# A change to a kernel

A Trainium2 kernel in Tile. Each change is traced through the code before it is run; then its result is given, and at the end why.

## The inputs

From the reference program:

~~~python
D_MODEL = 2048
BATCH = 1
SEQ = 512
DEPTH = 1
POOL_WINDOWS = (2, 4, 8, 16)
POOL_GROUPS = 4
POOL_GROUP_DIM = D_MODEL // 16
POOL_WIDTH = POOL_GROUPS * POOL_GROUP_DIM
GDN_HEAD_DIM = 128
GDN_HEADS = (3 * D_MODEL // 8) // GDN_HEAD_DIM
GDN_WIDTH = GDN_HEADS * GDN_HEAD_DIM
GDN_CONV = 4
GDN_CHUNK = 64
LRU_BLOCK_DIM = 128
LRU_WIDTH = D_MODEL - POOL_WIDTH - GDN_WIDTH
LRU_BLOCKS = LRU_WIDTH // LRU_BLOCK_DIM
LRU_CONV = 4
LRU_C = 8.0
IN_SIZES = (POOL_WIDTH, GDN_WIDTH, GDN_WIDTH, GDN_WIDTH, GDN_WIDTH, GDN_HEADS, GDN_HEADS, LRU_WIDTH, LRU_WIDTH)
IN_COLS = POOL_WIDTH + 4 * GDN_WIDTH + 2 * GDN_HEADS + 2 * LRU_WIDTH
D_FF = 3 * D_MODEL
FFN_CONV = 3
EPS = 1e-6
kernel_name = 'hymba_pool_gdn_rglru_convffn'
_drawn_inputs = setup_inputs
def setup_inputs(seed: int = 0) -> dict:
    key = jax.random.key(seed)
    ks = jax.random.split(key, 24)
    f32 = jnp.float32
    L = DEPTH
    nrm = lambda k, shape, sc: jax.random.normal(k, shape, f32) * sc
    gain = lambda k, shape: 1.0 + 0.02 * jax.random.normal(k, shape, f32)
    dt = jnp.exp(jax.random.uniform(ks[8], (L, GDN_HEADS), f32, np.log(1e-3), np.log(1e-1)))
    a0 = jax.random.uniform(ks[17], (L, LRU_WIDTH), f32, 0.9, 0.999) ** (1.0 / LRU_C)
    return {
        'x': nrm(ks[0], (BATCH, SEQ, D_MODEL), 1.0),
        'norm1_w': gain(ks[1], (L, D_MODEL)),
        'w_in': nrm(ks[2], (L, D_MODEL, IN_COLS), D_MODEL ** -0.5),
        'pool_w': nrm(ks[3], (L, POOL_GROUPS, POOL_GROUP_DIM, POOL_GROUP_DIM), POOL_GROUP_DIM ** -0.5),
        'pool_b': nrm(ks[4], (L, POOL_GROUPS, POOL_GROUP_DIM), 0.01),
        'pool_scale': 0.5 + 0.05 * jax.random.normal(ks[5], (L, POOL_WIDTH), f32),
        'gdn_conv_w': nrm(ks[6], (L, GDN_CONV, 3 * GDN_WIDTH), GDN_CONV ** -0.5),
        'gdn_a_log': jnp.log(jax.random.uniform(ks[7], (L, GDN_HEADS), f32, 1.0, 16.0)),
        'gdn_dt_bias': dt + jnp.log(-jnp.expm1(-dt)),
        'gdn_norm_w': gain(ks[9], (L, GDN_HEAD_DIM)),
        'lru_conv_w': nrm(ks[10], (L, LRU_CONV, LRU_WIDTH), LRU_CONV ** -0.5),
        'lru_conv_b': nrm(ks[11], (L, LRU_WIDTH), 0.01),
        'lru_wa': nrm(ks[12], (L, LRU_BLOCKS, LRU_BLOCK_DIM, LRU_BLOCK_DIM), LRU_BLOCK_DIM ** -0.5),
        'lru_ba': nrm(ks[13], (L, LRU_WIDTH), 0.01),
        'lru_wx': nrm(ks[14], (L, LRU_BLOCKS, LRU_BLOCK_DIM, LRU_BLOCK_DIM), LRU_BLOCK_DIM ** -0.5),
        'lru_bx': nrm(ks[15], (L, LRU_WIDTH), 0.01),
        'lru_lambda': jnp.log(a0 / (1.0 - a0)),
        'w_out': nrm(ks[16], (L, D_MODEL, D_MODEL), D_MODEL ** -0.5),
        'norm2_w': gain(ks[18], (L, D_MODEL)),
        'ffn_up': nrm(ks[19], (L, D_MODEL, 2 * D_FF), D_MODEL ** -0.5),
        'ffn_conv_w': nrm(ks[20], (L, FFN_CONV, D_FF), FFN_CONV ** -0.5),
        'ffn_down': nrm(ks[21], (L, D_FF, D_MODEL), D_FF ** -0.5),
        'final_norm_w': gain(ks[22], (D_MODEL,)),
    }
def setup_inputs(seed=0):
    import zlib
    import numpy as np
    out = dict(_drawn_inputs(seed))
    spreads = {}
    factors = {'norm1_w': 3.662,
     'pool_b': 64.0,
     'gdn_norm_w': 6.837,
     'lru_conv_b': 2.936,
     'lru_ba': 64.0,
     'lru_bx': 64.0,
     'norm2_w': 11.508,
     'final_norm_w': 7.944,
     'pool_scale': 6.437}
    for name, (base, spread) in spreads.items():
        noise = np.random.default_rng([zlib.crc32(name.encode()), seed]).standard_normal(out[name].shape)
        drawn = base * np.exp(spread * noise) if base else spread * noise
        out[name] = __import__('jax').numpy.asarray(drawn.astype(out[name].dtype))
    for name, factor in factors.items():
        out[name] = (out[name] * factor).astype(out[name].dtype)
    return out
~~~

## The kernel

This version passes the check below.

~~~python
from contextlib import ExitStack
import numpy as np
import concourse.bass as bass
import concourse.tile as tile
from concourse import mybir
F32 = mybir.dt.float32
F32R = mybir.dt.float32r
I32 = mybir.dt.int32
AF = mybir.ActivationFunctionType
ALU = mybir.AluOpType
AX = mybir.AxisListType
PSUM = bass.MemoryType.PSUM
DRAM = bass.MemoryType.DRAM
P = 128
S = 512
D = 2048
KT = D // P
NC = S // P
H = 6
NB = 6
NG = 4
WINS = (2, 4, 8, 16)
NFF = 48
EPS = 1e-6
NT = 11
NW = 4
_W = [("gcw", 72), ("lcw", 24), ("lcb", 6), ("lba", 6), ("lbx", 6), ("lam", 6), ("pb", 4), ("psc", 4),
      ("gnw", 1), ("fcw", 144), ("n1", 16), ("n2", 16), ("nf", 16)]
COL = {}
_o = 0
for _n, _w in _W:
    COL[_n] = _o
    _o += _w
NPRM = _o
U0, Q0, K0, V0, Z0, A0, XR0, GR0 = 0, 512, 1280, 2048, 2816, 3584, 3596, 4364
COL0 = {"u": U0, "q": Q0, "k": K0, "v": V0, "z": Z0, "xr": XR0, "gr": GR0}
ORDER = []
for _p in (0, 2, 4):
    ORDER += [("k", _p), ("k", _p + 1), ("q", _p), ("q", _p + 1), ("xr", _p), ("gr", _p),
              ("v", _p), ("v", _p + 1), ("xr", _p + 1), ("gr", _p + 1)]
ORDER += [("z", _h) for _h in range(H)] + [("u", _g) for _g in range(NG)]
UNITS = [(_k, _i, COL0[_k] + P * _i) for _k, _i in ORDER]
NU = len(UNITS)
KORDER = [4 + i for i in range(12)] + [0, 1, 2, 3]
G = 2
T_R, T_S, T_T, T_L = 0.216, 0.218, 0.109, 0.858
INV_WAIT = 14.0
DOWN_GAP = 1.2
ND = 4
MANUAL = {mybir.EngineType.PE}
def bc(ap, n):
    return ap.unsqueeze(2).broadcast_to([ap.shape[0], ap.shape[1], n])
class Body:
    def __init__(self, tc, io):
        self.tc, self.nc, self.io = tc, tc.nc, io
        self.now, self.cos, self.polling = 0.0, [], False
    def spawn(self, gen):
        self.cos.append([self.now, gen])
        self.poll()
    def poll(self):
        if self.polling:
            return
        self.polling = True
        for co in list(self.cos):
            if co[0] <= self.now and co in self.cos:
                try:
                    d = next(co[1])
                    co[0] = self.now + d
                except StopIteration:
                    self.cos.remove(co)
        self.polling = False
    def step(self, dt):
        self.now += dt
        self.poll()
    def ensure(self, cond):
        while not cond():
            self.now = max(self.now, min(c[0] for c in self.cos))
            self.poll()
    def mm_s(self, out, lhsT, rhs):
        self.nc.tensor.matmul(out, lhsT, rhs, start=True, stop=True)
        self.now += T_S
    def tr_s(self, out, in_):
        self.nc.tensor.transpose(out, in_, self.ident)
        self.now += T_T
    def rsqrt(self, out, a, tag, n, iters=3):
        nc = self.nc
        y = self.sm.tile([P, n], F32, tag=f"rs_y{n}", name=f"{tag}_y", bufs=3)
        t = self.sm.tile([P, n], F32, tag=f"rs_t{n}", name=f"{tag}_t", bufs=3)
        nc.vector.tensor_scalar(t.bitcast(I32), a.bitcast(I32), 1, None, op0=ALU.logical_shift_right)
        nc.vector.tensor_scalar(y.bitcast(I32), t.bitcast(I32), -1, 0x5F3759DF, op0=ALU.mult, op1=ALU.add)
        for i in range(iters):
            nc.vector.scalar_tensor_tensor(out=t, in0=y, scalar=-0.5, in1=y, op0=ALU.mult, op1=ALU.mult)
            nc.vector.tensor_tensor(out=t, in0=t, in1=a, op=ALU.mult)
            nc.vector.scalar_tensor_tensor(out=out if i == iters - 1 else y, in0=t, scalar=1.5, in1=y,
                                           op0=ALU.add, op1=ALU.mult)
    def softplus(self, pool, out, x, n, tag, sign=1.0):
        nc = self.nc
        ab = pool.tile([P, n], F32, tag=f"{tag}a", name=f"{tag}_abs")
        u = pool.tile([P, n], F32, tag=f"{tag}u", name=f"{tag}_u")
        s = pool.tile([P, n], F32, tag=f"{tag}s", name=f"{tag}_s")
        z = pool.tile([P, n], F32, tag=f"{tag}z", name=f"{tag}_z")
        nc.vector.tensor_scalar(ab, x, -1.0, None, op0=ALU.mult)
        nc.vector.tensor_tensor(out=u, in0=ab, in1=x, op=ALU.min)
        nc.scalar.activation(u, u, AF.Exp)
        nc.vector.tensor_scalar(s, u, 2.0, None, op0=ALU.add)
        nc.vector.reciprocal(s, s)
        nc.vector.tensor_tensor(out=s, in0=s, in1=u, op=ALU.mult)
        nc.vector.tensor_tensor(out=z, in0=s, in1=s, op=ALU.mult)
        nc.vector.memset(u, 1.0 / 17.0)
        for k in (15, 13, 11, 9, 7, 5, 3, 1):
            nc.vector.tensor_tensor(out=u, in0=u, in1=z, op=ALU.mult)
            nc.vector.tensor_scalar(u, u, 1.0 / k, None, op0=ALU.add)
        nc.vector.tensor_tensor(out=u, in0=u, in1=s, op=ALU.mult)
        nc.vector.tensor_scalar(ab, x, sign, 0.0, op0=ALU.mult, op1=ALU.max)
        nc.vector.scalar_tensor_tensor(out=out, in0=u, scalar=2.0, in1=ab, op0=ALU.mult, op1=ALU.add)
    def token_rstd(self, ssum, pool, tag, out):
        nc = self.nc
        n = ssum.shape[1] // P
        pt = self.aux.tile([P, S], F32, tag="aux", name=f"ps_{tag}")
        for c in range(n):
            nc.tensor.matmul(pt[:, c:c + 1], ssum[:, c * P:(c + 1) * P], self.ones[:, 0:1], start=True, stop=True)
            self.now += 0.43
        ms = pool.tile([P, n], F32, tag=f"ms{n}", name=f"ms_{tag}")
        nc.vector.tensor_scalar(ms, pt[:, 0:n], 1.0 / D, EPS, op0=ALU.mult, op1=ALU.add)
        rt = pool.tile([P, n], F32, tag=f"rt{n}", name=f"rt_{tag}")
        self.rsqrt(rt, ms, tag, n)
        yield 3.5
        ps = self.aux.tile([P, S], F32, tag="aux", name=f"{tag}_ps")
        for c in range(n):
            self.mm_s(ps[:, c * P:(c + 1) * P], rt[:, c:c + 1].broadcast_to([P, P]), self.ident)
        nc.scalar.copy(out=out, in_=ps[:, 0:n * P])
        self.rtok = rt
    def prep(self, src, name, pre="w"):
        nc = self.nc
        raw = self.wp.tile([P, 1024], F32, tag="raw", name=f"raw_{name}", bufs=3)
        nc.sync.dma_start(out=raw, in_=src)
        pool, n = (self.wp, NW) if pre == "w" else (self.wd, ND)
        hi = pool.tile([P, 1024], F32R, tag=pre + "hi", name=f"hi_{name}", bufs=n)
        lo = pool.tile([P, 1024], F32R, tag=pre + "lo", name=f"lo_{name}", bufs=n)
        nc.scalar.copy(out=hi, in_=raw)
        nc.vector.tensor_tensor(out=lo, in0=raw, in1=hi.bitcast(F32), op=ALU.subtract)
        return hi, lo
    def prep_half(self, src, i, name):
        return self.prep(src[:, 8 * i:8 * i + 8, :].rearrange("p k c -> p (k c)"), f"{name}_{i}")
    def prep_unit(self, src, name):
        return [self.prep_half(src, i, name) for i in range(2)]
    def mm3(self, ps, hi, lo, sl, a, b, start, stop):
        nc = self.nc
        nc.tensor.matmul(ps, hi[:, sl], a, start=start, stop=False)
        nc.tensor.matmul(ps, hi[:, sl], b, start=False, stop=False)
        nc.tensor.matmul(ps, lo[:, sl], a, start=False, stop=stop)
    def gemm(self, units, ah, al, before=None):
        for kt in range(KT):
            if before is not None:
                before(kt)
            sl = slice((kt % 8) * P, (kt % 8) * P + P)
            for ps, wts in units:
                hi, lo = wts[kt // 8]
                self.mm3(ps, hi, lo, sl, ah[kt], al[kt], kt == 0, kt == KT - 1)
                self.step(3 * T_R)
    def prm(self, name, i=0):
        return self.prmt[:, COL[name] + i:COL[name] + i + 1]
    def square_into(self, ssum, x, pool, d, tag, bufs, eng):
        nc = self.nc
        if d == 0:
            nc.scalar.activation(ssum, x, AF.Square)
            return
        sq = pool.tile([P, ssum.shape[1]], F32, tag=tag, name=f"sq{d}", bufs=bufs)
        nc.scalar.activation(sq, x, AF.Square)
        eng.tensor_tensor(out=ssum, in0=ssum, in1=sq, op=ALU.add)
    def split(self, x, n, name, scale=None):
        nc = self.nc
        h = self.ap_.tile([P, S], F32R, tag=f"ah{n}", name=f"{name}h{n}")
        l = self.ap_.tile([P, S], F32R, tag=f"al{n}", name=f"{name}l{n}")
        if scale is None:
            nc.scalar.copy(out=h, in_=x)
            nc.vector.tensor_tensor(out=l, in0=x, in1=h.bitcast(F32), op=ALU.subtract)
        else:
            nc.scalar.activation(h, x, AF.Copy, scale=scale)
            nc.vector.scalar_tensor_tensor(out=l, in0=x, scalar=scale, in1=h.bitcast(F32),
                                           op0=ALU.mult, op1=ALU.subtract)
        return h, l
    def run(self):
        tc, nc, io = self.tc, self.nc, self.io
        with ExitStack() as ctx:
            pool = lambda name, **k: ctx.enter_context(tc.tile_pool(name=name, **k))
            self.cp = cp = pool("const", bufs=1)
            self.sm = pool("small", bufs=1)
            self.wp = pool("wts", bufs=1)
            self.ap_ = pool("acts", bufs=1)
            self.mm = pool("mm", bufs=4, space=PSUM)
            self.aux = pool("aux", bufs=4, space=PSUM)
            self.dr = pool("scratch", bufs=1, space=DRAM)
            ctx.enter_context(tc.manual_schedule(engines=MANUAL))
            self.prmt = cp.tile([P, NPRM], F32, name="prmt")
            cst = cp.tile([P, 4, P], F32, name="cst")
            self.ident, self.upper, self.mask, self.ones = (cst[:, i, :] for i in range(4))
            self.cst = cst
            self.in_phase()
            self.out_phase()
    def psum(self, name):
        return self.mm.tile([P, S], F32, tag="mm", name=name)
    def auxt(self, name):
        return self.aux.tile([P, NC, P], F32, tag="aux", name=name)
    def tmp(self, name, shape=None):
        return self.tp.tile(shape or [P, S], F32, tag="t", name=name, bufs=NT)
    def in_phase(self):
        tc, nc, io = self.tc, self.nc, self.io
        with ExitStack() as ctx:
            pool = lambda name, **k: ctx.enter_context(tc.tile_pool(name=name, **k))
            self.yp = pool("y", bufs=1)
            g1 = self.g1 = pool("g1", bufs=1)
            self.gp = pool("gp", bufs=1)
            self.tp = pool("tp", bufs=1)
            self.hd = {h: {} for h in range(H)}
            self.pr = {p: {} for p in range(H // 2)}
            self.lh, self.y = {}, {}
            self.gates_ready = False
            ah, al = [], []
            wts = {0: [], 1: []}
            wab = g1.tile([P, KT, 12], F32, name="wab")
            wab2 = [self.wp.tile([P, 8, P], F32R, tag="whi", name=f"wab2_{i}", bufs=NW) for i in range(2)]
            ssum = g1.tile([P, S], F32, name="ssum1")
            psab = self.psum("psab")
            first = [self.psum("ps_f0"), self.psum("ps_f1")]
            for t in wab2:
                nc.gpsimd.memset(t[:, :, 24:P].bitcast(F32), 0.0)
            def x_tile(kt):
                xr = self.tmp(f"xraw{kt}")
                nc.sync.dma_start(out=xr, in_=io["xT"][:, kt, :])
                if kt == 0:
                    nc.sync.dma_start(out=self.prmt, in_=io["prm"])
                    nc.sync.dma_start(out=wab, in_=io["w_ab"])
                    for i, t in enumerate(wab2):
                        nc.scalar.copy(out=t[:, :, 0:12], in_=wab[:, 8 * i:8 * i + 8, :])
                        nc.vector.tensor_tensor(out=t[:, :, 12:24], in0=wab[:, 8 * i:8 * i + 8, :],
                                                in1=t[:, :, 0:12].bitcast(F32), op=ALU.subtract)
                h, l = self.split(xr, kt, "x", self.prm("n1", kt))
                ah.append(h)
                al.append(l)
                self.square_into(ssum, xr, self.tp, kt, "t", NT, nc.gpsimd)
            x_tile(0)
            wts[0].append(self.prep_half(io["w_in"][0], 0, "in0"))
            x_tile(1)
            wts[1].append(self.prep_half(io["w_in"][1], 0, "in1"))
            for kt in range(KT):
                if kt + 2 < KT:
                    x_tile(kt + 2)
                if kt == 4:
                    wts[0].append(self.prep_half(io["w_in"][0], 1, "in0"))
                    wts[1].append(self.prep_half(io["w_in"][1], 1, "in1"))
                if kt == 12:
                    nc.sync.dma_start(out=self.cst, in_=io["cst"])
                for t, a in enumerate((ah, al)):
                    nc.tensor.matmul(psab, wab2[kt // 8][:, kt % 8, :], a[kt], start=kt == 0 and t == 0,
                                     stop=kt == KT - 1 and t == 1)
                sl = slice((kt % 8) * P, (kt % 8) * P + P)
                for u in range(2):
                    hi, lo = wts[u][kt // 8]
                    self.mm3(first[u], hi, lo, sl, ah[kt], al[kt], kt == 0, kt == KT - 1)
                self.step(8 * T_R)
            del wts[0], wts[1]
            wts[2] = self.prep_unit(io["w_in"][2], "in2")
            wts[3] = self.prep_unit(io["w_in"][3], "in3")
            self.rstd = g1.tile([P, S], F32, name="rstd1b")
            self.rcnt = g1.tile([P, NG, 16], F32, name="rcnt")
            nc.sync.dma_start(out=self.rcnt, in_=io["rcnt"])
            self.spawn(self.gdn_gates(ssum, psab))
            self.lru_consts()
            self.start(0, first[0])
            self.start(1, first[1])
            out_w = {}
            for n in range(2, NU):
                ps = self.psum(f"ps_u{n}")
                self.gemm([(ps, wts.pop(n))], ah, al)
                if n + 2 < NU:
                    wts[n + 2] = self.prep_unit(io["w_in"][n + 2], f"in{n + 2}")
                else:
                    out_w[n + 2 - NU] = [self.prep_half(io["w_out"][n + 2 - NU], 0, f"o{n + 2 - NU}")]
                self.start(n, ps)
            for d in range(2):
                out_w[d].append(self.prep_half(io["w_out"][d], 1, f"o{d}"))
            self.ah, self.al = [], []
            def take(kt):
                for n in range(len(self.ah), min(KT, kt + 3)):
                    k = KORDER[n]
                    if n > kt and k not in self.y:
                        break
                    self.ensure(lambda: k in self.y)
                    yk = self.y[k]
                    if k >= 10:
                        yk = self.tmp(f"yr{k}")
                        nc.sync.dma_start(out=yk, in_=self.y[k])
                    h, l = self.split(yk, n, "y")
                    self.ah.append(h)
                    self.al.append(l)
            self.first_out = [self.psum(f"ps_o{d}") for d in range(2)]
            self.gemm([(self.first_out[d], out_w[d]) for d in range(2)], self.ah, self.al, before=take)
            assert not self.cos
            self.out_w = [None, None] + [self.prep_unit(io["w_out"][d], f"o{d}") for d in (2, 3)]
    def start(self, n, ps):
        kind, i, _ = UNITS[n]
        if kind in ("k", "q", "v"):
            self.spawn(self.gdn_front(kind, i, ps))
            if kind == "k" and i % 2 == 1:
                self.spawn(self.gdn_pair(i // 2))
            if kind == "v":
                self.spawn(self.gdn_scan(i))
        elif kind == "xr":
            self.spawn(self.lru_front(i, ps))
        elif kind == "gr":
            self.spawn(self.lru_gate(i, ps))
        elif kind == "z":
            self.spawn(self.z_gate(i, ps))
        else:
            self.spawn(self.pool_mixer(i, ps))
    def evac(self, ps, name):
        x1 = self.tmp(f"x1_{name}")
        self.nc.vector.tensor_tensor(out=x1, in0=ps, in1=self.rstd, op=ALU.mult)
        return x1
    def conv(self, x1, out, wname, i, K, bias=None):
        nc = self.nc
        w = lambda k: self.prm(wname, i * K + k)
        if bias is None:
            nc.scalar.activation(out, x1, AF.Copy, scale=w(K - 1))
        else:
            nc.scalar.activation(out, x1, AF.Identity, bias=bias, scale=w(K - 1))
        for d in range(1, K):
            nc.vector.scalar_tensor_tensor(out=out[:, d:], in0=x1[:, :S - d], scalar=w(K - 1 - d), in1=out[:, d:],
                                           op0=ALU.mult, op1=ALU.add)
    def gdn_gates(self, ssum, psab):
        nc, g1, io = self.nc, self.g1, self.io
        n = NC * H
        sel = g1.tile([P, 12], F32, name="sel")
        nc.sync.dma_start(out=sel, in_=io["sel"])
        hb = g1.tile([P, 2, H], F32, name="hb")
        nc.sync.dma_start(out=hb, in_=io["hb"].broadcast_to([P, 2, H]))
        abT = self.tmp("abT")
        nc.scalar.copy(out=abT, in_=psab)
        yield 1.5
        yield from self.token_rstd(ssum, g1, "n1", self.rstd)
        self.norm_ready = True
        pst = self.aux.tile([P, S], F32, tag="aux", name="ps_ab")
        for c in range(NC):
            nc.tensor.matmul(pst[:, c * 12:(c + 1) * 12], abT[:, c * P:(c + 1) * P], sel, start=True, stop=True)
            self.now += 0.43
        ab = g1.tile([P, NC, 12], F32, name="ab")
        nc.vector.tensor_tensor(out=ab, in0=pst[:, :NC * 12].rearrange("p (c h) -> p c h", c=NC),
                                in1=bc(self.rtok, 12), op=ALU.mult)
        t3 = lambda nm: g1.tile([P, NC, H], F32, name=nm)
        f2 = lambda t: t.rearrange("p c h -> p (c h)")
        beta, g, x, ea = t3("beta"), t3("g"), t3("gx"), g1.tile([P, 1, H], F32, name="ea")
        nc.vector.tensor_tensor(out=x, in0=ab[:, :, 0:H], in1=hb[:, 1:2, :].broadcast_to([P, NC, H]), op=ALU.add)
        nc.scalar.activation(beta, ab[:, :, H:2 * H], AF.Sigmoid)
        nc.scalar.activation(ea, hb[:, 0:1, :], AF.Exp)
        self.softplus(g1, f2(g), f2(x), n, "spg")
        nc.vector.scalar_tensor_tensor(out=g, in0=g, scalar=-1.0, in1=ea.broadcast_to([P, NC, H]),
                                       op0=ALU.mult, op1=ALU.mult)
        yield 9.0
        psg = self.aux.tile([P, S], F32, tag="aux", name="ps_g")
        nc.tensor.matmul(psg[:, 0:n], self.upper, f2(g), start=True, stop=True)
        nc.tensor.matmul(psg[:, n:2 * n], self.ones, f2(g), start=True, stop=True)
        self.now += 0.9
        G = g1.tile([P, 2, NC, H], F32, name="G")
        nc.vector.tensor_copy(G.rearrange("p a c h -> p (a c h)"), psg[:, 0:2 * n])
        eG = g1.tile([P, 2, NC, H], F32, name="eG")
        nc.scalar.activation(eG.rearrange("p a c h -> p (a c h)"), G.rearrange("p a c h -> p (a c h)"), AF.Exp)
        eD = t3("eD")
        nc.vector.tensor_tensor(out=eD, in0=G[:, 1], in1=G[:, 0], op=ALU.subtract)
        nc.scalar.activation(f2(eD), f2(eD), AF.Exp)
        neG = t3("neG")
        nc.vector.tensor_scalar(f2(neG), eG[:, 0].rearrange("p c h -> p (c h)"), -1.0, None, op0=ALU.mult)
        self.gg, self.G, self.eGl, self.eG, self.neG, self.eD, self.beta = g, G[:, 0], eG[:, 1], eG[:, 0], neG, eD, beta
        self.gates_ready = True
    def wait(self, cond, d=0.7):
        while not cond():
            yield d
    def gdn_front(self, kind, h, ps):
        nc, gp = self.nc, self.gp
        blk = {"q": 0, "k": 6, "v": 12}[kind] + h
        hd = self.hd[h]
        yield from self.wait(lambda: hasattr(self, "norm_ready"))
        x1 = self.evac(ps, f"{kind}{h}")
        cv = self.tmp(f"cv_{kind}{h}")
        self.conv(x1, cv, "gcw", blk, 4)
        if kind == "v":
            t = self.tmp(f"vT{h}")
        else:
            t = gp.tile([P, S], F32, tag=f"{kind}T", name=f"{kind}T{h}", bufs=3 if kind == "q" else 2)
        nc.scalar.activation(t, cv, AF.Silu)
        yield 8.0
        yield from self.wait(lambda: self.gates_ready)
        tok = self.auxt(f"tok_{kind}{h}")
        for c in range(NC):
            self.tr_s(tok[:, c, :], t[:, c * P:(c + 1) * P])
        if kind == "v":
            bv = gp.tile([P, NC, P], F32, tag="bv", name=f"bv{h}", bufs=2)
            nc.vector.tensor_tensor(out=bv, in0=tok, in1=bc(self.beta[:, :, h], P), op=ALU.mult)
            hd["bv"] = bv
            return
        sq = self.tmp(f"sq_{kind}{h}", [P, NC, P])
        ss = gp.tile([P, NC], F32, tag=f"ss_{kind}", name=f"ss_{kind}{h}", bufs=2)
        for c in range(NC):
            nc.scalar.activation(sq[:, c, :], tok[:, c, :], AF.Square, accum_out=ss[:, c:c + 1])
        nc.vector.tensor_scalar(ss, ss, EPS, None, op0=ALU.add)
        r = gp.tile([P, NC], F32, tag=f"r_{kind}", name=f"r_{kind}{h}", bufs=4)
        self.rsqrt(r, ss, f"r_{kind}{h}", NC)
        if kind == "q":
            nc.vector.tensor_scalar(r, r, float(P) ** -0.5, None, op0=ALU.mult)
            hd["rq"], hd["q"] = r, t
            yield from self.wait(lambda: "ft" in hd)
            pa = self.auxt(f"ps_at{h}")
            for c in range(NC):
                self.mm_s(pa[:, c, :], hd["k"][:, c * P:(c + 1) * P], t[:, c * P:(c + 1) * P])
            at = gp.tile([P, NC, P], F32, tag="at", name=f"at{h}", bufs=2)
            nc.vector.tensor_tensor(out=at, in0=pa, in1=hd["ft"], op=ALU.mult)
            hd["at"] = at
            return
        br = gp.tile([P, NC], F32, tag="br", name=f"br{h}", bufs=2)
        nc.vector.tensor_tensor(out=br, in0=r, in1=self.beta[:, :, h], op=ALU.mult)
        kb = self.tmp(f"kb{h}", [P, NC, P])
        nc.vector.tensor_tensor(out=kb, in0=tok, in1=bc(br, P), op=ALU.mult)
        dr = gp.tile([P, NC], F32, tag="dr", name=f"dr{h}", bufs=2)
        nc.vector.tensor_tensor(out=dr, in0=r, in1=self.eD[:, :, h], op=ALU.mult)
        kd = gp.tile([P, NC - 1, P], F32, tag="kd", name=f"kd{h}", bufs=3)
        nc.vector.tensor_tensor(out=kd, in0=tok[:, 0:NC - 1, :], in1=bc(dr[:, 0:NC - 1], P), op=ALU.mult)
        hd["kd"] = kd
        pg = self.auxt(f"ps_gb{h}")
        for c in range(NC):
            self.mm_s(pg[:, c, :], self.gg[:, c, h:h + 1].broadcast_to([P, P]), self.upper)
        ft = gp.tile([P, NC, P], F32, tag="ft", name=f"ft{h}", bufs=2)
        for c in range(NC):
            nc.vector.scalar_tensor_tensor(out=ft[:, c, :], in0=pg[:, c, :], scalar=self.G[:, c, h:h + 1],
                                           in1=self.mask, op0=ALU.subtract, op1=ALU.min)
        nc.scalar.activation(ft, ft, AF.Exp)
        nc.gpsimd.tensor_tensor(out=ft, in0=ft, in1=bc(r, P), op=ALU.mult)
        yield 7.0
        pk = self.auxt(f"ps_kb{h}")
        for c in range(NC):
            self.tr_s(pk[:, c, :], kb[:, c, :])
        kbT = gp.tile([P, NC, P], F32, tag="kbT", name=f"kbT{h}", bufs=3)
        nc.scalar.copy(out=kbT, in_=pk)
        yield 2.5
        pr = self.pr[h // 2]
        if "LT" not in pr:
            pr["LT"] = gp.tile([P, 2 * NC, P], F32, tag="LT", name=f"LT{h // 2}", bufs=1)
        pk = self.auxt(f"ps_kk{h}")
        for c in range(NC):
            self.mm_s(pk[:, c, :], t[:, c * P:(c + 1) * P], kbT[:, c, :])
        nc.vector.tensor_tensor(out=pr["LT"][:, (h % 2) * NC:(h % 2 + 1) * NC, :], in0=pk, in1=ft, op=ALU.mult)
        hd["k"], hd["kbT"], hd["ft"] = t, kbT, ft
    def gdn_pair(self, p):
        nc, gp = self.nc, self.gp
        hs = (2 * p, 2 * p + 1)
        yield from self.wait(lambda: all("ft" in self.hd[h] for h in hs))
        LT = self.pr[p]["LT"]
        d1 = self.dr.tile([4, 2 * NC, 32, 32], F32, tag="d1", name=f"d1_{p}", bufs=2)
        for b in range(4):
            nc.gpsimd.dma_start(out=d1[b].rearrange("n s c -> s n c"),
                                in_=LT[32 * b:32 * b + 32, :, 32 * b:32 * b + 32])
        ll = gp.tile([32, 32, 32], F32, tag="T", name=f"ll{p}", bufs=1)
        nc.gpsimd.dma_start(out=ll.rearrange("p s c -> p (s c)"), in_=d1.rearrange("b n s c -> (b n) (s c)"))
        tl = gp.tile([32, 32, 32], F32, tag="TT", name=f"tl{p}", bufs=1)
        nc.gpsimd.memset(tl, 0.0)
        nc.gpsimd.memset(tl.rearrange("p s c -> p (s c)")[:, 0:1024:33], 1.0)
        tm = gp.tile([32, 256], F32, tag="tm", name=f"tm{p}", bufs=1)
        for j in range(31):
            m = 31 - j
            t = tm[:, :m * (j + 1)].rearrange("p (a b) -> p a b", a=m)
            nc.gpsimd.tensor_tensor(out=t, in0=bc(ll[:, j, j + 1:32], j + 1),
                                    in1=tl[:, j:j + 1, 0:j + 1].broadcast_to([32, m, j + 1]), op=ALU.mult)
            nc.gpsimd.tensor_tensor(out=tl[:, j + 1:32, 0:j + 1], in0=tl[:, j + 1:32, 0:j + 1], in1=t,
                                    op=ALU.subtract)
            yield 1.0
        d2 = self.dr.tile([4, 2 * NC, 32, 32], F32, tag="d2", name=f"d2_{p}", bufs=2)
        nc.gpsimd.dma_start(out=d2.rearrange("b n s c -> (b n) (s c)"), in_=tl.rearrange("p s c -> p (s c)"))
        T = gp.tile([P, 2 * NC, P], F32, tag="T", name=f"T{p}", bufs=1)
        nc.gpsimd.memset(T, 0.0)
        for b in range(4):
            nc.gpsimd.dma_start(out=T[32 * b:32 * b + 32, :, 32 * b:32 * b + 32],
                                in_=d2[b].rearrange("n s c -> s n c"))
        yield INV_WAIT
        TT = gp.tile([P, 2 * NC, P], F32, tag="TT", name=f"TT{p}", bufs=1)
        nc.vector.transpose(TT.rearrange("p n c -> p (n c)"), T.rearrange("p n c -> p (n c)"))
        self.pr[p]["TT"] = TT
        for h in hs:
            s = slice((h % 2) * NC, (h % 2 + 1) * NC)
            self.spawn(self.tri_inverse(h, LT[:, s, :], T[:, s, :], TT[:, s, :]))
    def tri_inverse(self, h, LT, T, TT):
        nc = self.nc
        for lev in (32, 64):
            px = self.auxt(f"ps_x{h}_{lev}")
            for c in range(NC):
                self.mm_s(px[:, c, :], LT[:, c, :], T[:, c, :])
            X = self.tmp(f"X{h}_{lev}", [P, NC, P])
            nc.scalar.copy(out=X, in_=px)
            yield 3.0
            py = self.auxt(f"ps_yt{h}_{lev}")
            for c in range(NC):
                self.mm_s(py[:, c, :], X[:, c, :], TT[:, c, :])
            if lev == 32:
                pz = self.auxt(f"ps_y{h}_{lev}")
                for c in range(NC):
                    self.mm_s(pz[:, c, :], TT[:, c, :], X[:, c, :])
                for r in (0, 64):
                    nc.vector.tensor_scalar(TT[r:r + 32, :, r + 32:r + 64], py[r:r + 32, :, r + 32:r + 64],
                                            -1.0, None, op0=ALU.mult)
                    nc.vector.tensor_scalar(T[r + 32:r + 64, :, r:r + 32], pz[r + 32:r + 64, :, r:r + 32],
                                            -1.0, None, op0=ALU.mult)
            else:
                nc.vector.tensor_scalar(TT[0:64, :, 64:P], py[0:64, :, 64:P], -1.0, None, op0=ALU.mult)
            yield 3.0
        self.hd[h]["TT"] = TT
    def gdn_scan(self, h):
        nc, gp = self.nc, self.gp
        hd = self.hd[h]
        yield from self.wait(lambda: all(k in hd for k in ("TT", "at", "bv")))
        TT, at, kbT, bv, kd, qT = hd["TT"], hd["at"], hd["kbT"], hd["bv"], hd["kd"], hd["q"]
        o = self.tmp(f"o{h}", [P, NC, P])
        mo = gp.tile([P, NC], F32, tag="mo", name=f"mo{h}", bufs=2)
        sq = self.tmp(f"sqo{h}", [P, NC, P])
        st = None
        small = lambda tag, nm: self.tp.tile([P, P], F32, tag=tag, name=nm, bufs=3)
        for c in range(NC):
            if c == 0:
                r = bv[:, 0, :]
            else:
                a = self.auxt(f"ps_s{h}_{c}")
                self.mm_s(a[:, 0, :], kbT[:, c, :], st)
                self.mm_s(a[:, 1, :], qT[:, c * P:(c + 1) * P], st)
                r = small("r", f"r{h}_{c}")
                nc.vector.scalar_tensor_tensor(out=r, in0=a[:, 0, :], scalar=self.neG[:, c, h:h + 1], in1=bv[:, c, :],
                                               op0=ALU.mult, op1=ALU.add)
                o1 = small("o1", f"o1{h}_{c}")
                nc.scalar.activation(o1, a[:, 1, :], AF.Copy, scale=self.eG[:, c, h:h + 1])
                yield 1.6
            b = self.auxt(f"ps_v{h}_{c}")
            self.mm_s(b[:, 0, :], TT[:, c, :], r)
            vn = small("vn", f"vn{h}_{c}")
            nc.scalar.copy(out=vn, in_=b[:, 0, :])
            yield 1.6
            if c < NC - 1:
                d = self.auxt(f"ps_d{h}_{c}")
                self.mm_s(d[:, 0, :], kd[:, c, :], vn)
                st2 = small("st", f"st{h}_{c}")
                if c == 0:
                    nc.vector.tensor_copy(st2, d[:, 0, :])
                else:
                    nc.vector.scalar_tensor_tensor(out=st2, in0=st, scalar=self.eGl[:, c, h:h + 1], in1=d[:, 0, :],
                                                   op0=ALU.mult, op1=ALU.add)
                st = st2
            po = self.auxt(f"ps_o{h}_{c}")
            self.mm_s(po[:, 0, :], at[:, c, :], vn)
            if c == 0:
                nc.vector.tensor_copy(o[:, 0, :], po[:, 0, :])
            else:
                nc.vector.tensor_tensor(out=o[:, c, :], in0=po[:, 0, :], in1=o1, op=ALU.add)
            nc.scalar.activation(sq[:, c, :], o[:, c, :], AF.Square, accum_out=mo[:, c:c + 1])
            yield 1.8
        rq = hd["rq"]
        t = gp.tile([P, NC], F32, tag="mo2", name=f"mo2{h}", bufs=2)
        nc.vector.scalar_tensor_tensor(out=t, in0=rq, scalar=1.0 / P, in1=rq, op0=ALU.mult, op1=ALU.mult)
        nc.vector.tensor_tensor(out=mo, in0=mo, in1=t, op=ALU.mult)
        nc.vector.tensor_scalar(mo, mo, EPS, None, op0=ALU.add)
        fac = gp.tile([P, NC], F32, tag="fac", name=f"fac{h}", bufs=2)
        self.rsqrt(fac, mo, f"ro{h}", NC)
        nc.vector.tensor_tensor(out=fac, in0=fac, in1=rq, op=ALU.mult)
        nc.gpsimd.tensor_tensor(out=o, in0=o, in1=bc(fac, P), op=ALU.mult)
        yield 7.0
        pt = self.auxt(f"ps_ot{h}")
        for c in range(NC):
            self.tr_s(pt[:, c, :], o[:, c, :])
        yt = self.yp.tile([P, S], F32, name=f"y_gdn{h}")
        nc.scalar.activation(yt, pt.rearrange("p c d -> p (c d)"), AF.Copy, scale=self.prm("gnw"))
        hd["o"] = yt
    def z_gate(self, h, ps):
        nc, hd = self.nc, self.hd[h]
        x1 = self.evac(ps, f"z{h}")
        sz = self.tmp(f"sz{h}")
        nc.scalar.activation(sz, x1, AF.Silu)
        yield from self.wait(lambda: "o" in hd)
        nc.vector.tensor_tensor(out=hd["o"], in0=hd["o"], in1=sz, op=ALU.mult)
        self.y[4 + h] = hd["o"]
    def lru_consts(self):
        nc, g1 = self.nc, self.g1
        n = NB
        sp = g1.tile([P, n], F32, name="lsp")
        self.softplus(g1, sp, self.prmt[:, COL["lam"]:COL["lam"] + n], n, "spl", sign=-1.0)
        self.sc, self.nsc = g1.tile([P, n], F32, name="lsc"), g1.tile([P, n], F32, name="lnsc")
        nc.vector.tensor_scalar(self.sc, sp, -8.0, None, op0=ALU.mult)
        nc.vector.tensor_scalar(self.nsc, sp, 8.0, None, op0=ALU.mult)
    def lru_front(self, b, ps):
        nc, io = self.nc, self.io
        wl = self.gp.tile([P, 2, P], F32, tag="wl", name=f"wl{b}", bufs=2)
        nc.sync.dma_start(out=wl, in_=io["w_lru"][:, :, b, :])
        x1 = self.evac(ps, f"xr{b}")
        xc = self.tmp(f"xc{b}")
        self.conv(x1, xc, "lcw", b, 4, bias=self.prm("lcb", b))
        yield 8.0
        gates = []
        for gi, bn in enumerate(("lba", "lbx")):
            pg = self.aux.tile([P, S], F32, tag="aux", name=f"ps_l{b}_{gi}")
            nc.tensor.matmul(pg, wl[:, gi, :], xc, start=True, stop=True)
            self.now += T_L
            t = self.tmp(f"lg{b}_{gi}")
            nc.scalar.activation(t, pg, AF.Sigmoid, bias=self.prm(bn, b))
            gates.append(t)
        r, i = gates
        nc.gpsimd.tensor_tensor(out=i, in0=i, in1=xc, op=ALU.mult)
        a = self.tmp(f"la{b}")
        nc.scalar.activation(a, r, AF.Exp, scale=self.sc[:, b:b + 1])
        nc.scalar.activation(r, r, AF.Tanh, scale=self.nsc[:, b:b + 1])
        a2 = self.tmp(f"la2{b}")
        nc.gpsimd.tensor_tensor(out=a2, in0=a, in1=a, op=ALU.mult)
        nc.vector.scalar_tensor_tensor(out=a2, in0=a2, scalar=1.0, in1=r, op0=ALU.add, op1=ALU.mult)
        nc.scalar.activation(a2, a2, AF.Sqrt)
        nc.vector.memset(a2[:, 0:1], 1.0)
        nc.vector.tensor_tensor(out=i, in0=i, in1=a2, op=ALU.mult)
        hh = self.tmp(f"lh{b}")
        nc.vector.tensor_tensor_scan(out=hh, data0=a, data1=i, initial=0.0, op0=ALU.mult, op1=ALU.add)
        self.lh[b] = hh
    def lru_gate(self, b, ps):
        nc = self.nc
        x1 = self.evac(ps, f"gr{b}")
        nc.scalar.activation(x1, x1, AF.Gelu_apprx_tanh)
        yield from self.wait(lambda: b in self.lh)
        yl = self.tmp(f"yl{b}")
        nc.vector.tensor_tensor(out=yl, in0=self.lh[b], in1=x1, op=ALU.mult)
        y = self.dr.tile([P, S], F32, name=f"y_lru{b}")
        nc.gpsimd.dma_start(out=y, in_=yl)
        self.y[10 + b] = y
    def pool_mixer(self, g, ps):
        nc = self.nc
        win = WINS[g]
        wp = self.gp.tile([P, P], F32, tag="wl", name=f"wp{g}", bufs=2)
        nc.sync.dma_start(out=wp, in_=self.io["w_pool"][:, g, :])
        u = self.evac(ps, f"u{g}")
        s, k = u, 1
        while k < win:
            s2 = self.tmp(f"pl{g}_{k}")
            nc.scalar.copy(out=s2[:, :k], in_=s[:, :k])
            nc.vector.tensor_tensor(out=s2[:, k:], in0=s[:, k:], in1=s[:, :S - k], op=ALU.add)
            s, k = s2, 2 * k
        d = self.tmp(f"pd{g}")
        nc.vector.scalar_tensor_tensor(out=d, in0=s, scalar=1.0 / win, in1=u, op0=ALU.mult, op1=ALU.subtract)
        nc.vector.tensor_tensor(out=d[:, :win], in0=s[:, :win], in1=self.rcnt[:, g, :win], op=ALU.mult)
        nc.vector.tensor_tensor(out=d[:, :win], in0=d[:, :win], in1=u[:, :win], op=ALU.subtract)
        yield 6.0
        pp = self.aux.tile([P, S], F32, tag="aux", name=f"ps_p{g}")
        nc.tensor.matmul(pp, wp, d, start=True, stop=True)
        self.now += T_L
        y = self.tmp(f"y_pool{g}")
        nc.vector.tensor_scalar(y, pp, self.prm("pb", g), self.prm("psc", g), op0=ALU.add, op1=ALU.mult)
        self.y[g] = y
    def out_phase(self):
        tc, nc, io = self.tc, self.nc, self.io
        with ExitStack() as ctx:
            pool = lambda name, **k: ctx.enter_context(tc.tile_pool(name=name, **k))
            xp = pool("xacc", bufs=1)
            g2 = pool("g2", bufs=1)
            fp = pool("ffn", bufs=1)
            self.wd = pool("wdown", bufs=1)
            acc = []
            for d in range(KT):
                t = xp.tile([P, S], F32, name=f"acc{d}")
                nc.sync.dma_start(out=t, in_=io["xT"][:, d, :])
                acc.append(t)
            ssum = g2.tile([P, S], F32, tag="ssum", name="ssum2")
            rstd = g2.tile([P, S], F32, tag="rstd", name="rstd2")
            ah, al = [], []
            def out_done(d, ps):
                nc.vector.tensor_tensor(out=acc[d], in0=acc[d], in1=ps, op=ALU.add)
                self.square_into(ssum, acc[d], fp, d, "v1", 2, nc.gpsimd)
            def take(kt):
                while len(ah) < min(KT, kt + 3):
                    d = len(ah)
                    h, l = self.split(acc[d], d, "m", self.prm("n2", d))
                    ah.append(h)
                    al.append(l)
            out_done(0, self.first_out[0])
            out_done(1, self.first_out[1])
            wts = self.out_w
            up = {}
            for d in range(2, KT):
                ps = self.psum(f"ps_o{d}")
                self.gemm([(ps, wts[d])], self.ah, self.al)
                if d + 2 < KT:
                    wts.append(self.prep_unit(io["w_out"][d + 2], f"o{d + 2}"))
                else:
                    up[d + 2 - KT] = self.prep_unit(io["w_up"][0, d + 2 - KT], f"up{d + 2 - KT}")
                out_done(d, ps)
            gh, gl = {}, {}
            def up_weights(n):
                if n < 2 * NFF:
                    up[n] = self.prep_unit(io["w_up"][n // 2, n % 2], f"up{n}")
            def down_weights(j0, i):
                return [self.prep(io["w_down"][j][:, 1024 * i:1024 * i + 1024], f"d{j}_{i}", "d")
                        for j in range(j0, j0 + G)]
            def down_tile(j0, wd, d, sl):
                ps = self.aux.tile([P, S], F32, tag="aux", name=f"ps_d{j0}_{d}")
                n = sl.stop - sl.start
                wsl = slice((d % 8) * P, (d % 8) * P + P)
                for i in range(G):
                    hi, lo = wd[i]
                    self.mm3(ps[:, :n], hi, lo, wsl, gh[j0 + i][:, sl], gl[j0 + i][:, sl], i == 0, i == G - 1)
                self.now += 3 * G * T_R * n / S
                nc.vector.tensor_tensor(out=acc[d][:, sl], in0=acc[d][:, sl], in1=ps[:, :n], op=ALU.add)
            def down(j0):
                yield 6.0
                for d in range(KT):
                    if d % 8 == 0:
                        wd = down_weights(j0, d // 8)
                        yield 2.0
                    down_tile(j0, wd, d, slice(0, S))
                    yield DOWN_GAP
            def glu(j, pg):
                x1 = fp.tile([P, S], F32, tag="x1", name=f"fx{j}", bufs=2)
                nc.vector.tensor_tensor(out=x1, in0=pg, in1=rstd, op=ALU.mult)
                cv = fp.tile([P, S], F32, tag="cv", name=f"fc{j}", bufs=1)
                self.conv(x1, cv, "fcw", j, 3)
                nc.scalar.activation(cv, cv, AF.Gelu_apprx_tanh)
                return cv
            def glu2(j, cv, pv):
                v1 = fp.tile([P, S], F32, tag="v1", name=f"fv{j}", bufs=2)
                nc.vector.tensor_tensor(out=v1, in0=pv, in1=rstd, op=ALU.mult)
                nc.vector.tensor_tensor(out=v1, in0=v1, in1=cv, op=ALU.mult)
                gh[j] = fp.tile([P, S], F32R, tag="gh", name=f"gh{j}", bufs=4)
                gl[j] = fp.tile([P, S], F32R, tag="gl", name=f"gl{j}", bufs=4)
                nc.scalar.copy(out=gh[j], in_=v1)
                nc.vector.tensor_tensor(out=gl[j], in0=v1, in1=gh[j].bitcast(F32), op=ALU.subtract)
            for j in range(NFF):
                if j == 0:
                    pg, pv = self.psum("ps_g0"), self.psum("ps_v0")
                    take(1)
                    self.gemm([(pg, up.pop(0)), (pv, up.pop(1))], ah, al, before=take)
                    up_weights(2)
                    up_weights(3)
                    for _ in self.token_rstd(ssum, g2, "n2", rstd):
                        pass
                    cv = glu(j, pg)
                else:
                    pg = self.psum(f"ps_g{j}")
                    self.gemm([(pg, up.pop(2 * j))], ah, al)
                    up_weights(2 * j + 2)
                    cv = glu(j, pg)
                    pv = self.psum(f"ps_v{j}")
                    self.gemm([(pv, up.pop(2 * j + 1))], ah, al)
                    up_weights(2 * j + 3)
                glu2(j, cv, pv)
                if j % G == G - 1 and j < NFF - 1:
                    self.ensure(lambda: not self.cos)
                    self.spawn(down(j - G + 1))
            self.ensure(lambda: not self.cos)
            j0 = NFF - G
            wl = [down_weights(j0, i) for i in range(2)]
            HS = S // 2
            s3 = g2.tile([P, 2, HS], F32, tag="ssum", name="ssum3")
            r3 = g2.tile([P, 2, HS], F32, tag="rstd", name="rstd3")
            def finish(t):
                sl = slice(t * HS, (t + 1) * HS)
                yield 3.0
                yield from self.token_rstd(s3[:, t, :], g2, f"n3_{t}", r3[:, t, :])
                for d in range(0, KT, 2):
                    o = fp.tile([P, 2, HS], F32, tag="x1", name=f"out{d}_{t}", bufs=2)
                    for e in range(2):
                        nc.vector.scalar_tensor_tensor(out=o[:, e, :], in0=acc[d + e][:, sl],
                                                       scalar=self.prm("nf", d + e), in1=r3[:, t, :],
                                                       op0=ALU.mult, op1=ALU.mult)
                    nc.sync.dma_start(out=io["outT"][:, d:d + 2, sl], in_=o)
                    yield 1.0
            for t in range(2):
                sl = slice(t * HS, (t + 1) * HS)
                for d in range(KT):
                    down_tile(j0, wl[d // 8], d, sl)
                    self.square_into(s3[:, t, :], acc[d][:, sl], fp, d, "v1", 2, nc.gpsimd)
                    self.step(0.0)
                self.spawn(finish(t))
            self.ensure(lambda: not self.cos)
def _layout(inputs):
    c = np.ascontiguousarray
    a = {k: np.asarray(v) for k, v in inputs.items()}
    ch = lambda v: v.reshape(-1, P).T
    r = {}
    x = a["x"][0]
    r["x"] = c(x)
    r["xT"] = c(x.reshape(S, KT, P).transpose(2, 1, 0))
    w = a["w_in"][0].reshape(KT, P, -1)
    r["w_in"] = c(np.stack([w[:, :, c0:c0 + P].transpose(1, 0, 2) for _, _, c0 in UNITS]))
    r["w_ab"] = c(w[:, :, A0:A0 + 12].transpose(1, 0, 2))
    wo = a["w_out"][0].reshape(KT, P, KT, P)[np.array(KORDER)]
    r["w_out"] = c(wo.transpose(2, 1, 0, 3))
    r["w_up"] = c(a["ffn_up"][0].reshape(KT, P, 2, NFF, P).transpose(3, 2, 1, 0, 4))
    r["w_down"] = c(a["ffn_down"][0].reshape(NFF, P, D))
    r["w_lru"] = c(np.stack([a["lru_wa"][0], a["lru_wx"][0]]).transpose(2, 0, 1, 3))
    r["w_pool"] = c(a["pool_w"][0].transpose(1, 0, 2))
    taps = lambda v: v.reshape(v.shape[0], -1, P).transpose(2, 1, 0).reshape(P, -1)
    cols = {"gcw": taps(a["gdn_conv_w"][0]), "lcw": taps(a["lru_conv_w"][0]), "lcb": ch(a["lru_conv_b"][0]),
            "lba": ch(a["lru_ba"][0]), "lbx": ch(a["lru_bx"][0]), "lam": ch(a["lru_lambda"][0]),
            "pb": ch(a["pool_b"][0]), "psc": ch(a["pool_scale"][0]), "gnw": ch(a["gdn_norm_w"][0]),
            "fcw": taps(a["ffn_conv_w"][0]), "n1": ch(a["norm1_w"][0]), "n2": ch(a["norm2_w"][0]),
            "nf": ch(a["final_norm_w"])}
    r["prm"] = c(np.concatenate([cols[n] for n, _ in _W], axis=1))
    r["hb"] = c(np.stack([a["gdn_a_log"][0], a["gdn_dt_bias"][0]])[None])
    i = np.arange(P)
    up = i[None, :] >= i[:, None]
    r["cst"] = c(np.stack([np.eye(P), up, np.where(up, 0.0, -1e30), np.ones((P, P))]).astype(np.float32)
                 .transpose(1, 0, 2))
    sel = np.zeros((P, 12), np.float32)
    sel[:12] = sel[12:24] = np.eye(12)
    r["sel"] = sel
    cnt = np.stack([np.minimum(np.arange(16) + 1, n) for n in WINS]).astype(np.float32)
    r["rcnt"] = c(np.broadcast_to((np.float32(1) / cnt)[None], (P, NG, 16)))
    return r
def kernel(**inputs):
    import concourse.bacc as bacc
    from concourse.bass_utils import run_bass_kernel_spmd
    nc = bacc.Bacc("TRN2", target_bir_lowering=False, num_devices=1)
    arrays, io = {}, {}
    for name, v in _layout(inputs).items():
        arrays[f"in_{name}"] = v
        io[name] = nc.dram_tensor(f"in_{name}", v.shape, mybir.dt.from_np(v.dtype), kind="ExternalInput").ap()
    io["outT"] = nc.dram_tensor("outT", (P, KT, S), F32, kind="ExternalOutput").ap()
    with tile.TileContext(nc) as tc:
        Body(tc, io).run()
    r = run_bass_kernel_spmd(nc, [arrays], core_ids=[0])
    o = np.asarray(r.results[0]["outT"])
    return np.ascontiguousarray(o.transpose(2, 1, 0)).reshape(1, S, D)
~~~

## The check

Each version is built for the chip and then run in the instruction-level simulator with its race detector on. The run must end, and the outputs must be finite and agree with the reference within bounds. A version can fail by a data race, a semaphore race, a deadlock, NaN or inf, wrong values, a read of memory that it has not written, or a refusal by the build. The simulator fills memory that was never written with NaN and refuses most reads of bytes that still belong to an earlier tile. Tile gives a tile its slot at its first write; tiles of one tag take their slots in the order in which the code first writes them, while other ready work may be reordered; a deadlock over slots is found when the kernel is built.

## Change 1, to the kernel above

~~~diff
--- before.py
+++ after.py
@@ -47,7 +47,7 @@
 INV_WAIT = 14.0
 DOWN_GAP = 1.2
 ND = 4
-MANUAL = {mybir.EngineType.PE}
+MANUAL = {mybir.EngineType.PE, mybir.EngineType.DVE, mybir.EngineType.Activation, mybir.EngineType.Pool, mybir.EngineType.SP}
 def bc(ap, n):
     return ap.unsqueeze(2).broadcast_to([ap.shape[0], ap.shape[1], n])
 class Body:
~~~

### Trace

1. The diff has one hunk. `MANUAL` grows from PE alone to PE, DVE, Activation, Pool and SP, and its only use is `tc.manual_schedule(engines=MANUAL)` in `run`. No buffer, tag, shape, bank or index is edited. What alters is the order of issue: instructions of the listed engines keep the order in which the code emits them, where before only PE's did.

2. Names. `mybir.EngineType.PE` is already in use; the four new members follow the naming of the stack (DVE, Activation, Pool, SP). The enum itself is not printed, so a refusal by name stays a small possibility and nothing more.

3. What full code order demands. A tile's slot is taken at its first write, and when all of the tag's slots are held, that write waits until an earlier tile of the tag is released, meaning all of that tile's accessors are done. If the release depends on an instruction emitted later on the engine that is waiting, the queue cannot advance. So the question for each tag is whether any first write comes, in code order, before the readers that free its slot. ACT, DVE and Pool queues are strict FIFO, as the Trainium skill says in its page on PSUM, so nothing on the chip jumps ahead either.

4. Tag `whi`, `bufs=NW` = 4. First writes in code order: `wab2_0` and `wab2_1`, by `nc.gpsimd.memset(t[:, :, 24:P].bitcast(F32), 0.0)`; then `hi_in0_0` after `x_tile(0)`, and `hi_in1_0` after `x_tile(1)`, each by `nc.scalar.copy(out=hi, in_=raw)`. Four tiles, four slots, all full before the loop. `wlo` holds only `lo_in0_0` and `lo_in1_0` by then.

5. Loop, first trips. kt=0 emits `x_tile(2)`, kt=1 `x_tile(3)`, kt=2 `x_tile(4)`, kt=3 `x_tile(5)`. Each emits on ACT the split `nc.scalar.activation(h, x, AF.Copy, scale=scale)` and a Square. PE reads `wab2[kt // 8]` and `wts[u][kt // 8]`, so index 0 throughout. No fifth `whi` tile is asked for yet.

6. Middle trip, kt=4. `x_tile(6)` is emitted first, then `wts[0].append(self.prep_half(io["w_in"][0], 1, "in0"))`. Its `nc.scalar.copy(out=hi, in_=raw)` is the first write of the fifth `whi` tile. Which slot can be free? `wab2_0`, `hi_in0_0` and `hi_in1_0` are all read with index `kt // 8 == 0`, hence through kt=7. `wab2_1` is read from kt=8 to kt=15. The earliest release of any of the four is therefore the PE work of kt=7.

7. What does PE need for kt=7? `self.mm3(first[u], hi, lo, sl, ah[kt], al[kt], ...)` and the `psab` matmul read `ah[7]`. That tile is written by the ACT split in `x_tile(7)`, called at kt=5 through `x_tile(kt + 2)`. In code order this ACT instruction stands behind the two prep copies of kt=4. Could PE reach kt=7 otherwise? PE is also in code order and has operands only through kt=6.

8. The cycle closes: ACT's copy into `hi_in0_1` waits for a `whi` slot; the slot waits for PE's kt=7 reads; those wait for `ah[7]`; `ah[7]` waits on ACT behind that same copy. With Activation unpinned, `x_tile(7)`'s split is ready work that may pass the copy, and the first-write rule does not stop it, because `ah7` is of another tag. The pinned engine list removes exactly that freedom.

9. Does another tag break the cycle or come earlier? `raw` has 3 slots: `raw_in0_0` and `raw_in1_0` are consumed at once, so `raw_in0_1` loads freely. Tag `t` has 11 slots, and each `xraw` and square tile has its accessors inside its own `x_tile`, emitted at once. The `ah` and `al` tags are one per kt. PSUM `mm` holds `psab`, `ps_f0` and `ps_f1` in 4 slots. Nothing earlier sticks.

10. Remaining places, briefly. `prep_unit` in the main loop runs after the `gemm` that frees its slots, so its order is sound. In `take`, `self.ensure` emits producers before their consumers. Neither frees the block at kt=4.

11. Weighing: the cycle of steps 6 to 8 holds on every schedule that obeys code order on ACT and PE, and it lies in the opening projection loop. The builder allocates slots while ordering, so the forecast is that it will find no instruction able to proceed and report a deadlock. Races and values are not reached; an enum-name refusal ranks far behind.

Verdict before the run: it deadlocks (chance of passing: 4 in 100).

### Result

The version deadlocked.

~~~text
DeadlockException: Deadlock detected!
Tile hi_in0_1_213 (needed by I-215, InstTensorCopy from kernel.py::140) is waiting for a slot of tag 'whi' of pool 'wts' (bufs=4); all of that tag's slots are held by hi_in0_0_115, hi_in1_0_130, wab2_0_92, wab2_1_93.
If the tiles on a line above must be live at the same time, raise bufs= for their tag or give some of them another tag.
  line 823, in kernel: with tile.TileContext(nc) as tc:
~~~

## Trying a fix

Steps 6 to 8 found this fault: `hi_in0_1_213` is the fifth `whi` tile. Its holders `wab2_0_92`, `hi_in0_0_115` and `hi_in1_0_130` need kt=7 on PE, and `wab2_1_93` needs later trips. The second-half preps must be emitted after kt=7 and before their use at kt=8.

~~~diff
--- before.py
+++ after.py
@@ -247,5 +247,5 @@
                 if kt + 2 < KT:
                     x_tile(kt + 2)
-                if kt == 4:
+                if kt == 8:
                     wts[0].append(self.prep_half(io["w_in"][0], 1, "in0"))
                     wts[1].append(self.prep_half(io["w_in"][1], 1, "in1"))
~~~

At kt=8 three `whi` slots have all their readers already emitted, `ah[7]` included, and two are needed; the matmuls of that trip follow the preps. No tile or byte is added and the five engines stay listed. The remaining risk is a later tag, such as `TT` with one slot or `t` with eleven, whose coroutine readers come after a new first write. A rough count of their emission times finds room. Chance of passing: 86 in 100.

The patched version passed the check.

The run bears out the cause: with the two preps emitted at kt=8, the build orders every instruction and the check passes. It also shows that no later tag blocks; the version was not run on a chip. The patch cures the fault for the check, with all five engines still listed. The try's statement that the preps must be emitted after kt=7 is stricter than the cycle asks. From kt=5 on, `x_tile(7)` already stands ahead of the preps, so by the code the copy could wait on ACT while PE ran through kt=7 and freed the slots; that place was not tried. The patch gives up the earlier place of the two preps, four trips ahead of their use. Of those preps only the loads into `raw` could run early, because the copies into `hi` had to wait for the reads of kt=7 in any case.

## Why change 1 failed

The deciding rule comes from the builder: a tile takes its slot at its first write, and the slot is free only once all accessors of the earlier tile are done. On an engine fixed to code order, those accessors must not depend on work emitted behind that write. Before the change ACT was unpinned, so the split of `x_tile(7)`, which writes tiles of another tag, could be scheduled ahead of the waiting copy.

On a chip. The build stops while the instructions are being ordered, so no program exists and nothing reaches a chip.

The trace in hindsight. Steps 4 to 8 decided it, and they hold. Step 2 left the enum names open; the build got as far as slot allocation, and the patched version passes with the full list, so the names are valid.

The passing run also settles what step 10 treated briefly: with all five engines pinned, no later tag blocks. The trace named no second fault and none appeared.

To carry over. When an engine that writes pool tiles is pinned to code order, check for each tag whether a first write beyond `bufs` is emitted, on that same engine, ahead of an accessor whose completion must free the slot, or ahead of work which such an accessor needs, directly or through other engines.
